# A change to a kernel

A Trainium2 kernel in Tile. Each change is traced through the code before it is run; then its result is given, and at the end why.

## The inputs

From the reference program:

~~~python
D_MODEL = 1024
BATCH = 1
SEQ = 512
DEPTH = 2
GRID_W = 64
NUM_MIXERS = 2
HEAD_DIM = 64
MIX_WIDTH = D_MODEL
A_HEADS = MIX_WIDTH // HEAD_DIM
A_WIN_ROWS = 8
A_WIN_COLS = 16
B_Q_HEADS = MIX_WIDTH // HEAD_DIM
B_KV_HEADS = 4
B_QBLK = 128
ROPE_THETA = 10000.0
ROPE_SECTION = HEAD_DIM // 2
PLE_DIM = 256
NORM_EPS = 1e-6
DEPTH_2 = 1
NSA_HEADS = 8
NSA_KV = 2
NSA_REP = NSA_HEADS // NSA_KV
RWKV_HEADS = 8
NSA_WIDTH = NSA_HEADS * HEAD_DIM
RWKV_WIDTH = RWKV_HEADS * HEAD_DIM
MIX_WIDTH_2 = NSA_WIDTH + RWKV_WIDTH
KV_WIDTH = NSA_KV * HEAD_DIM
ROPE_DIM = HEAD_DIM // 4
ROPE_THETA_2 = 500000.0
CMP_BLOCK = 32
CMP_STRIDE = 16
CMP_HIDDEN = 256
SEL_BLOCK = 64
SEL_TOPK = 8
WINDOW = 512
Q_BLOCK = 128
DECAY_RANK = 64
ICLR_RANK = 64
RWKV_SHIFT_WIDTH = 3 * RWKV_WIDTH + DECAY_RANK + ICLR_RANK
IN_SIZES = (NSA_WIDTH, KV_WIDTH, KV_WIDTH, KV_WIDTH, KV_WIDTH, KV_WIDTH, KV_WIDTH,
            3 * NSA_HEADS, NSA_WIDTH, RWKV_SHIFT_WIDTH, RWKV_WIDTH)
RMS_EPS = 1e-6
def setup_inputs(seed=0):
    out = dict(first_inputs(seed))
    for name, value in second_inputs(seed + 1).items():
        if name != "x":
            out[name + "_2"] = value
    return out
def setup_inputs(seed=0):
    import zlib
    import numpy as np
    out = dict(_drawn_inputs(seed))
    spreads = {}
    factors = {'norm_g': 5.456,
     'a_rpb': 6.865,
     'b_q_norm': 8.0,
     'b_k_norm': 8.0,
     'ple_norm_g': 12.869,
     'cmp_pos_k_2': 8.0,
     'cmp_w1_k_2': 3.064,
     'cmp_w2_k_2': 2.768,
     'cmp_pos_v_2': 5.071,
     'decay_up_2': 8.0,
     'k_k_2': 21.249,
     'gn_w_2': 2.815,
     'gn_b_2': 7.459}
    for name, (base, spread) in spreads.items():
        noise = np.random.default_rng([zlib.crc32(name.encode()), seed]).standard_normal(out[name].shape)
        drawn = base * np.exp(spread * noise) if base else spread * noise
        out[name] = __import__('jax').numpy.asarray(drawn.astype(out[name].dtype))
    for name, factor in factors.items():
        out[name] = (out[name] * factor).astype(out[name].dtype)
    return out
~~~

## The kernel

This version passes the check below. Parts that the changes do not touch are left out, as marked.

~~~python
import math
from contextlib import ExitStack
import numpy as np
import concourse.bass as bass
import concourse.tile as tile
from concourse import mybir
from concourse._compat import with_exitstack
F32 = mybir.dt.float32
F32R = mybir.dt.float32r
I32 = mybir.dt.int32
AF = mybir.ActivationFunctionType
OP = mybir.AluOpType
AX = mybir.AxisListType
S = 512
D = 1024
KT = 8
TT = 4
P = 128
HD = 64
UNIT = 1024
NEG = -1.0e30
EPS = 1e-6
def weight_units():
    units = {}
    def cols(key, w, c0):
        units[key] = (w, [(kt, c0) for kt in range(KT)], 128)
# ... lines 27 to 46 left out
        for hf in range(2):
            for j in range(4):
                block(("wo", l, hf, j), wo, 2 * j, 2, 512 * hf, 512)
        for hf in range(2):
# ... lines 51 to 55 left out
    for hh in range(2):
# ... lines 57 to 72 left out
    for hf in range(2):
# ... lines 74 to 76 left out
UNITS = weight_units()
# ... lines 78 to 98 left out
class Net:
    def __init__(self, ctx, tc, a):
# ... lines 101 to 103 left out
        self.small = ctx.enter_context(tc.tile_pool(name="small", bufs=3))
# ... lines 105 to 107 left out
    def fetch(self, *keys):
        nc = self.nc
        for key in keys:
            if key in self.w:
                continue
            _, ks, n = UNITS[key]
            nk = len(ks)
            raw = self.raw_unit(key)
# ... lines 116 to 126 left out
    def raw_unit(self, key):
        _, ks, n = UNITS[key]
        m = len(ks) * n
        raw = self.turn("wraw").tile([P, UNIT], F32, name="wraw")
# ... lines 131 to 134 left out
    def banks(self, ctx, name, side=None, **tags):
        pool = ctx.enter_context(self.tc.tile_pool(name=name, bufs=1, space=bass.MemoryType.PSUM, side=side, reuse_waits="tile"))
# ... lines 137 to 141 left out
    def cols(self, key, act):
        return next(self.cols_parts(key, act, 1))
# ... lines 144 to 148 left out
        ps = self.bank("mm")
# ... lines 150 to 156 left out
    def rows(self, ps, units, act, t, k0=0):
# ... lines 158 to 213 left out
    def gain(self, pool, name, row, bufs=2):
# ... lines 215 to 219 left out
    def gain_banks(self, pool, name, row):
# ... lines 221 to 223 left out
        one = pool.tile([1, P], F32, name="ones", bufs=1)
        nc.vector.memset(one, 1.0)
        banks = [self.bank("sc") for _ in range(2)]
        for hf, ps in enumerate(banks):
            nc.tensor.matmul(ps, lhsT=one, rhs=g[:, 512 * hf:512 * hf + 512], start=True, stop=True)
        return Columns(banks)
    def act_tile(self, pool, n, dt=F32R):
        return pool.tile([P, KT, S], dt, name="act%d" % n)
    def half_tile(self, n, dt=F32):
        return self.act2.tile([P, 2048], dt, name="half%d" % n)
# ... lines 234 to 239 left out
    def rstd(self, stats, t):
        nc = self.nc
        ms = self.small.tile([P, 1], F32, name="ms")
        nc.vector.tensor_scalar(ms, stats[:, t, 0, 0:1], stats[:, t, 0, 1:2], D * EPS, op0=OP.add, op1=OP.add)
        return self.rsqrt(ms, 1, half_log=5)[:, 0:1]
# ... lines 245 to 248 left out
        for hf in range(2):
# ... lines 250 to 260 left out
    def natural(self, act):
        out = self.new_act()
        nc = self.nc
        engines = iter(TT * (nc.vector.tensor_copy, nc.vector.tensor_copy, nc.scalar.copy, nc.scalar.copy))
        for t in range(TT):
            for a, o in zip(act, out):
                for ks in (slice(0, 4), slice(4, 8)):
                    next(engines)(o[:, ks].rearrange("p k (r c) -> p k r c", r=8)[:, :, :, 16 * t:16 * t + 16],
                                               a[:, ks, t * P:t * P + P].rearrange("p k (c r) -> p k r c", r=8))
        return out
# ... lines 271 to 293 left out
    def ple(self, l, act, pool, pT):
        nc = self.nc
        def ahead(hf):
# ... lines 297 to 299 left out
            for t in range(TT):
                pps = self.bank("sc")
                self.rows(pps, pu, pT, t)
                pp = pool.tile([P, 512], F32, name="pp", bufs=4)
# ... lines 304 to 306 left out
        for hf in range(2):
# ... lines 308 to 310 left out
            for t in range(TT):
                pp = pps[t]
                ps = self.bank("mm")
                self.rows(ps, us, act, t)
                th = pool.tile([P, 512], F32, name="th", bufs=2)
# ... lines 316 to 321 left out
    def load_p(self, l, pool):
        nc = self.nc
        raw = pool.tile([P, 2, S], F32, name="p_raw", bufs=1)
        nc.scalar.dma_start(out=raw, in_=self.a["pT"][l])
        hi = pool.tile([P, 2, S], F32R, name="p_hi", bufs=1)
        lo = pool.tile([P, 2, S], F32R, name="p_lo", bufs=1)
        self.split(hi, lo, raw)
        return hi, lo
    def silu2(self, pool, ps, name, bufs=2):
        nc = self.nc
        g = pool.tile([P, 512], F32, name=name, bufs=4 if name == "st2" else bufs)
        nc.scalar.activation(g, ps, AF.Tanh, scale=0.5)
        nc.vector.scalar_tensor_tensor(g, g, 1.0, ps, op0=OP.add, op1=OP.mult)
        return g
    def padded(self, pool, name, n, cols=S, zero=None):
        tiles = [pool.tile([P, 2, cols], F32R, name="%s%d" % (name, j), bufs=1) for j in range(n)]
        for t in tiles:
            for e in range(2):
                (zero or self.nc.gpsimd.memset)(t[64 - 64 * e:128 - 64 * e, e].bitcast(F32), 0.0)
        return tiles
    def mixer_a(self, act, oT, pool):
        nc = self.nc
        Kls = self.padded(pool, "a_Kl", 2)
        for qd in range(4):
# ... lines 346 to 348 left out
            for tp in range(2):
                ps = self.bank("mm").rearrange("p (t n) -> p t n", t=2)
                for j in range(2):
                    self.rows(ps[:, j], us, act, 2 * tp + j)
                pv = ps.rearrange("p t (h d) -> p (t h) d", h=4)
                vv = V[:, 2 * tp:2 * tp + 2].rearrange("p t h n -> p (t h) n")
                self.split(vv[:, :, 0:64], vv[:, :, 64:128], pv)
            for i in (2 * qd, 2 * qd + 1):
                ps = self.cols(("a_q", i), act)
                Q = pool.tile([P, 2, S], F32R, name="a_Q", bufs=2)
                for e in range(2):
                    d, o = slice(64 * e, 64 * e + 64), slice(64 - 64 * e, 128 - 64 * e)
                    nc.scalar.mul(Q[d, e], ps[d], 0.125)
                    nc.vector.scalar_tensor_tensor(Q[o, e], ps[d], 0.125, Q[d, e].bitcast(F32), op0=OP.mult, op1=OP.subtract)
                ps = self.cols(("a_k", i), act)
                Kh = pool.tile([P, 2, S], F32R, name="a_Kh", bufs=2)
                Kl = Kls[i % 2]
                for e in range(2):
                    d, o = slice(64 * e, 64 * e + 64), slice(64 - 64 * e, 128 - 64 * e)
                    nc.scalar.copy(Kh[d, e], ps[d])
                    nc.scalar.copy(Kh[o, e], ps[d])
                    nc.vector.tensor_sub(Kl[d, e], ps[d], Kh[d, e].bitcast(F32))
                ps = self.cols(("a_g", i), act)
                g = self.silu2(pool, ps, "a_gate")
                sm = pool.tile([P, S], F32, name="a_sum", bufs=2)
# ... lines 374 to 379 left out
    def a_head(self, pool, Q, Kh, Kl, bias, V, e, out):
        nc = self.nc
        d, o = slice(64 * e, 64 * e + 64), slice(64 - 64 * e, 128 - 64 * e)
# ... lines 383 to 385 left out
        for b in range(4):
# ... lines 387 to 397 left out
            mn = self.small.tile([P, 1], F32, name="a_mn")
            nc.vector.tensor_tensor_reduce(out=w, in0=ps, in1=bias[:, (0, 1, 1, 2)[b]], scale=-1.0, scalar=3e38,
                                           op0=OP.add, op1=OP.min, accum_out=mn)
            den = self.small.tile([P, 1], F32, name="a_den")
            nc.scalar.activation(w, w, AF.Exp, bias=mn, scale=-1.0, accum_out=den)
            rd = self.small.tile([P, 1], F32, name="a_rd")
# ... lines 404 to 419 left out
        nc.scalar.copy(out[d], U[o])
        nc.vector.tensor_tensor(out[d], U[d], out[d], op=OP.add)
    def rope_tables(self, keep, pool, name, scale):
# ... lines 423 to 427 left out
        nc.sync.dma_start(out=g[:, 0], in_=bass.AP(tensor=src.tensor, offset=src.offset, ap=[[0, P], [1, HD]]))
        for hf in range(2):
            nc.sync.dma_start(out=g[:, 1].rearrange("p (s h f) -> p s h f", s=2, h=2)[:, :, hf],
                              in_=bass.AP(tensor=src.tensor, offset=src.offset + 16 - 16 * hf, ap=[[0, P], [32, 2], [1, 16]]))
# ... lines 432 to 439 left out
    def qk_rows(self, pool, us, act, tabs, evac, bank="mm"):
# ... lines 441 to 446 left out
        for tp in range(2):
            ps = self.bank(bank)
            for j in range(2):
                self.rows(ps[:, 256 * j:256 * j + 256], us, act, 2 * tp + j)
                if j == 0 and not early:
                    yield None
            sq = scr("b_scr")
            nc.scalar.activation(sq, ps, AF.Square)
            ss = self.small.tile([P, 8], F32, name="b_ss")
# ... lines 456 to 461 left out
            ts = slice(2 * tp, 2 * tp + 2)
# ... lines 463 to 466 left out
            for tt in range(2):
                for hf in range(2):
                    vw = lambda ap: ap.rearrange("p (h s f e) -> p h s f e", h=4, s=2, f=2)
                    sv = s[:, 2 * tp + tt].rearrange("p (s f e) -> p s f e", s=2, f=2)[:, :, hf]
                    E.tensor_tensor(vw(t2[:, 256 * tt:256 * tt + 256])[:, :, :, hf],
                                            vw(qn[:, 256 * tt:256 * tt + 256])[:, :, :, 1 - hf],
                                            sv[:, None].to_broadcast([P, 4, 2, 16]), op=OP.mult)
            rv = rot[:, ts].rearrange("p t n -> p (t n)")
            nc.vector.tensor_tensor(rv, rv, t2, op=OP.add)
            yield tp
        for pr in range(2):
# ... lines 478 to 481 left out
            yield 2 + pr
    def mixer_b(self, act, oT, pool, last):
        nc = self.nc
        hs = lambda e: slice(64 * e, 64 * e + 64)
# ... lines 486 to 488 left out
        Kh = pool.tile([P, 4, S], F32R, name="b_Kh", bufs=1)
        Kl = self.padded(pool, "b_Kl", 2)
        def put_k(pr, ps):
            for e in range(2):
                k = 2 * pr + e
                nc.scalar.copy(Kh[hs(e), k], ps[hs(e)])
                nc.scalar.copy(Kh[hs(1 - e), k], ps[hs(e)])
# ... lines 496 to 498 left out
        for tp in self.qk_rows(pool, us, act, tk, put_k, "u"):
            if tp > 1:
                continue
            ps = self.bank("mm")
            for j in range(2):
                self.rows(ps[:, 256 * j:256 * j + 256], uv, act, 2 * tp + j)
            vv = V[:, 2 * tp:2 * tp + 2].rearrange("p t h n -> p (t h) n")
            self.split(vv[:, :, 0:64], vv[:, :, 64:128], ps.rearrange("p (h d) -> p h d", d=HD))
        def group(g, Q, gates):
# ... lines 508 to 511 left out
            def put_q(pr, ps):
                for e in range(2):
                    q = pool.tile([P, S], F32R, name="b_Q", bufs=5)
                    nc.scalar.copy(q[hs(gp)], ps[hs(e)])
                    nc.vector.tensor_sub(q[hs(1 - gp)], ps[hs(e)], q[hs(gp)].bitcast(F32))
                    Q.append(q)
            for n in self.qk_rows(pool, us, act, tq, put_q, "sc" if g == 0 else "mm"):
                if n is not None and n > 1:
                    for ps in self.cols_parts(("b_g", 2 * g + n - 2), act, 1 if g == 0 else 2):
                        if ps is None:
                            yield
                    gate = pool.tile([P, S], F32, name="b_gate", bufs=2)
                    nc.scalar.activation(gate, ps, AF.Tanh, scale=0.5)
                    nc.vector.scalar_tensor_tensor(gate, gate, 1.0, ps, op0=OP.add, op1=OP.mult)
                    gates.append(gate)
                yield
        Q, gates = [], []
        for _ in group(0, Q, gates):
            pass
        for g in range(4):
            Qn, gn = [], []
            fill = group(g + 1, Qn, gn) if g < 3 else last
            for pr in range(2):
                i = 2 * g + pr
                for bp in range(2):
                    U = self.bank("u").rearrange("p (b e q) -> p b e q", b=2, e=2)
                    for bb in range(2):
                        if (pr, bp, bb) != (0, 0, 0):
                            next(fill, None)
                        self.b_block(pool, Q[2 * pr:2 * pr + 2], Kh[:, g], Kl[g // 2][:, g % 2], V[:, :, g], 2 * bp + bb, U[:, bb])
                    sm = pool.tile([P, 2, P], F32, name="b_sum", bufs=2)
                    for e in range(2):
                        nc.scalar.copy(sm[hs(e)], U[hs(1 - e), :, e])
                        nc.vector.tensor_tensor(sm[hs(e)], U[hs(e), :, e], sm[hs(e)], op=OP.add)
                    sv = sm.rearrange("p b q -> p (b q)")
                    cs = slice(256 * bp, 256 * bp + 256)
                    nc.gpsimd.tensor_tensor(sv, sv, gates[pr][:, cs], op=OP.mult)
                    self.split(oT[0][:, i, cs], oT[1][:, i, cs], sv, eng_lo=self.pool_sub)
            for _ in fill if g < 3 else ():
                pass
            Q, gates = Qn, gn
    def b_block(self, pool, Q, Kh, Kl, V, b, U):
        nc = self.nc
        Pt = []
        for e in range(2):
# ... lines 557 to 559 left out
            mn = self.small.tile([P, 1], F32, name="b_mn")
            nc.vector.tensor_reduce(mn, ps, axis=AX.X, op=OP.max, negate=True)
            pt = pool.tile([P, S], F32, name="b_P", bufs=6)
            den = self.small.tile([P, 1], F32, name="b_den")
            nc.scalar.activation(pt, ps, AF.Exp, bias=mn, scale=1.0, accum_out=den)
            rd = self.small.tile([P, 1], F32, name="b_rd")
# ... lines 566 to 582 left out
    def bcast(self, pool, name, off, n, tag=None, bufs=1):
        t = pool.tile([P, n], F32, name=tag or name, bufs=bufs)
        src = self.a[name]
        self.nc.sync.dma_start(out=t, in_=bass.AP(tensor=src.tensor, offset=src.offset + off, ap=[[0, P], [1, n]]))
# ... lines 587 to 592 left out
    def middle_norm(self, pool, act, g2, xf, t, stats):
        nc = self.nc
        m = self.small.tile([P, 2], F32, name="mid_m")
# ... lines 596 to 602 left out
        for hf in range(2):
            c = slice(512 * hf, 512 * hf + 512)
            nc.vector.scalar_tensor_tensor(h[:, c], xs[:, c], r[:, 1:2], g2[:, c], op0=OP.mult, op1=OP.mult)
        nc.scalar.mul(xs, xs, r[:, 0:1])
        o = bass.AP(tensor=xf.tensor, offset=xf.offset + 16 * t * D, ap=[[D, 16], [64 * D, 8], [1, D]])
        nc.sync.dma_start(out=o, in_=xs)
        self.transposed(act, h, t)
    def group_rows(self, keys, act, tp, n=256):
        ps = self.bank("mm")
        for j in range(2):
            self.rows(ps[:, 256 * j:256 * j + 256], keys, act, 2 * tp + j)
        return ps
    def rwkv_consts(self, pool):
        nc = self.nc
        for name, shape, n in (("tri", [P, 3, P], 384), ("ind", [P, 2], 2)):
            raw = pool.tile([P, 768], F32, name="rkv", bufs=4)[:, :n]
            nc.sync.dma_start(out=raw, in_=self.a[name].rearrange("p a n -> p (a n)") if n > 2 else self.a[name])
# ... lines 620 to 630 stand in the diff
        t_ = lambda shape, n: pool.tile(shape, F32, name=n, bufs=1)
        return {"GC": t_([P, 4, 8], "GC"), "bonus": t_([P, TT, 8], "bonus"),
                "kw": kw.rearrange("p (t h j n) -> p t h j n", t=4, h=8, j=2),
                "q": self.half_tile(0).rearrange("p (t r n) -> p t r n", t=4, r=4),
# ... lines 635 to 660 stand in the diff
                nc.scalar.dma_start(out=self.d_low[j, t], in_=th)
    def rwkv_mu(self, pool, hh, n0, n1, name):
        mu = pool.tile([P, n1 - n0, 256], F32, name=name, bufs=1)
        src = self.a["shift_mu"]
        self.nc.sync.dma_start(out=mu, in_=bass.AP(tensor=src.tensor, offset=src.offset + 512 * n0 + 256 * hh, ap=[[0, P], [512, n1 - n0], [1, 256]]))
        return mu
    def rwkv_proj(self, act, hh, names, mu, stage):
        nc = self.nc
        for name in names:
            n = "rkv".index(name)
            keys = [("r_" + name, hh, j) for j in range(2)]
            self.fetch(*keys)
            us = [self.w.pop(k) for k in keys]
            for tp in range(2):
                ps = self.group_rows(us, act, tp)
                r = stage(n, tp)
                p2 = ps.rearrange("p (t n) -> p t n", t=2)
                m = mu[:, names.index(name), None, :].to_broadcast([P, 2, 256])
# ... lines 679 to 697 stand in the diff
    def blocks(self, d, i=0, n=P):
        return bass.AP(tensor=d.tensor, offset=d.offset + 4128 * i, ap=[[4128, n], [P, 32], [1, 32]])
    def head_rows(self, d, t, h0, n):
        return bass.AP(tensor=d.tensor, offset=d.offset + (8 * t + h0) * 129 * P, ap=[[P, P], [129 * P, n], [1, P]])
    def rwkv_local(self, pool, hh, t, par, st):
        nc = self.nc
        tmp = lambda: pool.tile([P, 256], F32, name="rt", bufs=13)
        heads = lambda ap: ap.rearrange("p (h d) -> p h d", d=HD)
        V = nc.vector
        G = nc.gpsimd
        cs = slice(256 * hh, 256 * hh + 256)
        low = pool.tile([P, 2, 256], F32, name="low", bufs=2)
        nc.sync.dma_start(out=low, in_=self.d_low[:, t, :, cs].rearrange("j p n -> p j n"))
        raw = pool.tile([P, 3, 256], F32, name="rkv", bufs=4)
        x = pool.tile([P, 3, 256], F32, name="rkv", bufs=4)
        for o, dst, d in zip((1, 0), (raw, x), self.d_raw[hh]):
# ... lines 714 to 716 left out
        V.tensor_tensor(x, x, raw, op=OP.add)
        r, k, v = (x[:, n] for n in range(3))
        nc.sync.dma_start(out=self.d_v[t, :, cs], in_=v)
        G.tensor_tensor(kr, k, par["k_k"], op=OP.mult)
        G.tensor_tensor(km, a1, par["k_a"], op=OP.mult)
# ... lines 722 to 724 left out
        ss = self.small.tile([P, 8], F32, name="l_ss")
# ... lines 726 to 737 left out
        def expo(ps, sign=1.0):
# ... lines 739 to 748 left out
        for pr in range(2):
            o = pb[:, 256 + 2 * pr:258 + 2 * pr]
            w = slice(128 * pr, 128 * pr + 128)
# ... lines 752 to 754 left out
        nc.scalar.activation(st["GC"][:, 2 * hh:2 * hh + 2, 2 * t:2 * t + 2], pb[:, 256:260].rearrange("p (r c) -> p r c", r=2), AF.Exp)
# ... lines 756 to 759 left out
        nc.scalar.copy(st["kw"][:, t, 4 * hh:4 * hh + 4, 0], heads(kr))
        V.tensor_tensor(e1, e1, r, op=OP.mult)
        ps = self.bank("x")
# ... lines 763 to 768 left out
        nc.scalar.copy(st["q"][:, t, 2 * hh:2 * hh + 2], ps[:, 256:512].rearrange("p (r n) -> p r n", r=2))
# ... lines 770 to 772 left out
        ps = self.bank("x")
# ... lines 774 to 779 left out
        for pr in range(2):
            pair = [self.bank("x") for _ in range(2)]
            for j in range(2):
                for i, (lt, rt) in enumerate(((Th, Xh), (Th, Xl), (Tl, Xh))):
                    for e in range(2):
                        d = slice(64 * e, 64 * e + 64)
                        nc.tensor.matmul(pair[e][:, 256 * j:256 * j + 256], lhsT=lt[d, j, pr], rhs=rt[d, :, pr], start=i == 0, stop=i == 2,
                                         skip_group_check=True)
            for e, ps in enumerate(pair):
# ... lines 789 to 794 left out
                d = slice(64 * e, 64 * e + 64)
                nc.tensor.matmul(ps[:, 64:192], lhsT=v[:, P * pr:P * pr + P], rhs=am[:, P:256], start=True, stop=True, skip_group_check=True)
                nc.scalar.copy(st["kw"][:, t, 4 * hh + h, 1], ps[:, 0:64])
                nc.scalar.copy(y0[d, pr], ps[d, 64:192])
        nc.sync.dma_start(out=self.head_rows(self.d_a, t, 4 * hh, 4), in_=ab[:, :, 0])
        for c in range(2):
            w = slice(64 * c, 64 * c + 64)
            nc.sync.dma_start(out=self.d_aq[t, w, 4 * hh:4 * hh + 4], in_=ab[w, :, 1, w])
# ... lines 803 to 810 left out
        G.tensor_tensor(sq, sq, par["r_k"], op=OP.mult)
        V.tensor_reduce(st["bonus"][:, t, 4 * hh:4 * hh + 4], heads(sq), axis=AX.X, op=OP.add)
    def rwkv_triangles(self, pool):
        nc = self.nc
        A = pool.tile([P, 32, 32], F32, name="big4", bufs=3)
        nc.scalar.dma_start(out=A, in_=self.blocks(self.d_a))
        T = pool.tile([P, 32, 32], F32, name="big4", bufs=3)
        nc.vector.memset(T, 0.0)
        nc.vector.memset(T.rearrange("p a b -> p (a b)")[:, 0:1024:33], 1.0)
        return A, T
    def rwkv_solve(self, pool, A, T):
        nc = self.nc
        for s in range(31):
            for j0, j1 in ((0, min(s + 1, 8)), (8, s + 1)):
                if j1 <= j0:
                    continue
                n, w = j1 - j0, 31 - s
                o = pool.tile([P, S], F32, name="KT", bufs=2)[:, :n * w].rearrange("p (j t) -> p j t", j=n)
                tv = T[:, j0:j1, s + 1:]
# ... lines 830 to 835 stand in the diff
    def rwkv_loads(self, pool, t):
        nc = self.nc
        KB, VU = ([pool.tile([P, S], F32, name=n, bufs=b) for _ in range(2)] for n, b in (("KB", 4), ("VU", 4)))
        for b in range(2):
            w, o = slice(64 * b, 64 * b + 64), slice(64 - 64 * b, 128 - 64 * b)
            nc.sync.dma_start(out=KB[b][w], in_=self.d_kb[t, 0, w])
            nc.sync.dma_start(out=KB[b][o], in_=self.d_kb[t, 1, w])
            nc.sync.dma_start(out=VU[b][o], in_=self.d_v[t, w])
        E = pool.tile([P, 8, P], F32, name="big4", bufs=3)
        nc.sync.dma_start(out=E, in_=self.head_rows(self.d_a, t, 0, 8))
        for c in range(4):
            w = slice(32 * c, 32 * c + 32)
            nc.gpsimd.memset(E[w, :, w], 0.0)
        return KB, VU, E
    def rwkv_applied(self, pool, t, st, E):
        nc = self.nc
        T = pool.tile([P, 8, P], F32, name="big4", bufs=3)
        nc.scalar.dma_start(out=T, in_=self.head_rows(self.d_t, t, 0, 8))
# ... lines 854 to 862 left out
        for hh in range(2):
            hs = slice(4 * hh, 4 * hh + 4)
            z = pool.tile([P, 4, 2, HD], F32, name="z", bufs=3)
            nc.scalar.copy(flat(z), apply(T[:, hs], st["kw"][:, t, hs]))
            z2 = pool.tile([P, 4, 2, HD], F32, name="z", bufs=3)
            nc.scalar.copy(flat(z2), apply(E[:, hs], z))
# ... lines 869 to 871 left out
        ps = self.bank("ch").rearrange("p (r n) -> p r n", r=4)
# ... lines 873 to 875 left out
        nc.scalar.copy(KT, ps)
# ... lines 877 to 882 left out
    def rwkv_chain(self, pool, t, s, st, KB, VU, U, KT):
        nc = self.nc
        V, G = nc.vector, nc.gpsimd
        at = lambda e: slice(64 * e, 64 * e + 64)
# ... lines 887 to 905 left out
    def rwkv_gates(self, pool, act):
        nc = self.nc
        for hh in range(2):
            keys = [("r_g", hh, j) for j in range(2)]
            self.fetch(*keys)
            us = [self.w.pop(k) for k in keys]
            for tp in range(2):
                ps = self.group_rows(us, act, tp)
                g = self.silu2(pool, ps, "st2")
                nc.sync.dma_start(out=self.d_rgate[2 * tp:2 * tp + 2, :, 256 * hh:256 * hh + 256].rearrange("t p n -> p t n"),
                                  in_=g.rearrange("p (t n) -> p t n", t=2))
            yield hh
    def rwkv_out(self, pool, t, par, st, s, VU):
        nc = self.nc
        V, G = nc.vector, nc.gpsimd
        at = lambda e: slice(64 * e, 64 * e + 64)
        heads = lambda ap: ap.rearrange("p (h d) -> p h d", d=HD)
        spread = lambda ap: ap.unsqueeze(2).to_broadcast([P, 8, HD])
        tmp = lambda: pool.tile([P, S], F32, name="ct", bufs=2)
# ... lines 925 to 937 left out
        ps = self.bank("ch")
# ... lines 939 to 942 left out
        ss = self.small.tile([P, 8], F32, name="l_ss")
# ... lines 944 to 946 left out
        y = pool.tile([P, S], F32, name="r_y", bufs=1)
# ... lines 948 to 967 left out
    def nsa_keys(self, keep, pool, act, st):
        nc = self.nc
        hs = lambda e: slice(64 * e, 64 * e + 64)
# ... lines 971 to 974 left out
        for n in ("s", "w"):
# ... lines 976 to 980 left out
            for t in range(TT):
# ... lines 982 to 984 left out
                nc.scalar.copy(kx[:, t], ps[:, 0:P])
                vv = V[:, t]
                self.split(vv[:, :, 0:64], vv[:, :, 64:128], ps[:, P:256].rearrange("p (g d) -> p g d", g=2))
                if n == "w":
                    nc.scalar.activation(gl[:, t], ps[:, 256:280], AF.Tanh, scale=0.5)
                yield
# ... lines 991 to 994 left out
            Kh = keep.tile([P, 2, S], F32R, name="n_Kh" + n, bufs=1)
            Kl, = self.padded(keep, "n_Kl" + n, 1)
            for g in range(2):
                nc.scalar.copy(Kh[hs(g), g], ps[hs(g)])
                nc.scalar.copy(Kh[hs(1 - g), g], ps[hs(g)])
# ... lines 1000 to 1003 left out
    def nsa_blocks(self, pool, act, rst):
        nc = self.nc
        hs = lambda e: slice(64 * e, 64 * e + 64)
        for n in ("k", "v"):
            pos = self.pos[n]
            ps = self.cols(("n_%sc" % n,), act)
# ... lines 1010 to 1014 left out
    def nsa_compress(self, keep, pool, rst, st):
        nc = self.nc
        hs = lambda e: slice(64 * e, 64 * e + 64)
        for n in ("k", "v"):
            X = rst["X"]["kv".index(n)]
            ps = self.bank("cu")
            for j in range(4):
                if j:
                    yield
# ... lines 1024 to 1029 left out
            th = pool.tile([P, 124], F32, name="n_th", bufs=1)
            nc.scalar.activation(th, ps[:, :124], AF.Tanh, scale=0.5)
            hid = pool.tile([P, 2, 2, 32], F32, name="n_hid", bufs=1)
            nc.vector.memset(hid, 0.0)
            for nt in range(2):
                nc.vector.scalar_tensor_tensor(hid[:, nt, :, 0:31], th[:, 62 * nt:62 * nt + 62].rearrange("p (g c) -> p g c", g=2), 1.0,
                                               ps[:, 62 * nt:62 * nt + 62].rearrange("p (g c) -> p g c", g=2), op0=OP.add, op1=OP.mult)
            w2 = pool.tile([P, 2, HD], F32, name="n_w2", bufs=1)
            nc.sync.dma_start(out=w2, in_=self.a["cmp_w2_" + n].rearrange("(k p) d -> p k d", p=P))
            ps = self.bank("cu")
            if n == "k":
# ... lines 1041 to 1046 left out
                nc.scalar.mul(Kh[0:64], o, 0.5)
                nc.scalar.mul(Kh[64:128], o, 0.5)
# ... lines 1049 to 1051 left out
            else:
# ... lines 1053 to 1058 left out
                nc.scalar.mul(V[:, :, 0:64], o, 0.5)
                nc.vector.scalar_tensor_tensor(V[:, :, 64:128], o, 0.5, V[:, :, 0:64].bitcast(F32), op0=OP.mult, op1=OP.subtract)
                st["cv"] = V
    def nsa_queries(self, pool, q, g, tp, out, done=None):
        nc = self.nc
        hs = lambda e: slice(64 * e, 64 * e + 64)
        ps = self.bank("mm").rearrange("p (r n) -> p r n", r=2)
# ... lines 1066 to 1068 left out
        for e in range(2):
            o = out(e)
            nc.scalar.copy(o[hs(g)], ps[hs(e)])
# ... lines 1072 to 1074 left out
    def nsa_rows(self, keep, pool, act, rst, st):
# ... lines 1076 to 1078 left out
        for g in range(2):
# ... lines 1080 to 1083 left out
            for tp in range(2):
                ps = self.group_rows(us, act, tp)
                q = pool.tile([P, 2, 256], F32, name="st2", bufs=4)
                nc.scalar.mul(q.rearrange("p t n -> p (t n)"), ps, 0.125)
                qs.append(q)
                yield
            if g == 1:
                self.nsa_scores(keep, pool, 0, rst["Qc"], st)
            halves = [slice(256 * tp, 256 * tp + 256) for tp in range(2)]
            for tp in range(2):
                self.nsa_queries(pool, qs[tp], g, tp, lambda e: rst["Qc"][:, e, :, halves[tp]])
                self.rope16(pool, qs[tp], 4, 2 * tp)
            yield
            for pr in range(2):
                gate = self.silu2(pool, self.cols(("n_g", 2 * g + pr), act), "st2")
                nc.sync.dma_start(out=self.d_ngate[2 * g + pr], in_=gate)
                yield
# ... lines 1101 to 1103 left out
    def nsa_scores(self, keep, pool, g, Qc, st):
# ... lines 1105 to 1107 left out
        ps = self.bank("mm").rearrange("p (b h c) -> p b h c", b=4, h=4)
# ... lines 1109 to 1116 left out
        small = lambda n: pool.tile([P, 16], F32, name=n, bufs=1)
        mx, den, rd = small("n_mx"), small("n_den"), small("n_rd")
        nc.vector.tensor_tensor(pc, ps, wide(0), op=OP.add)
# ... lines 1120 to 1129 left out
    def nsa_group(self, pool, mix, Qr, g, st):
        nc = self.nc
        hs = lambda e: slice(64 * e, 64 * e + 64)
# ... lines 1133 to 1136 left out
        for pr in range(2):
            i = 2 * g + pr
            gate = pool.tile([P, S], F32, name="n_gate", bufs=2)
            nc.sync.dma_start(out=gate, in_=self.d_ngate[i])
            for bp in range(2):
# ... lines 1142 to 1145 left out
                for e in range(2):
                    nc.scalar.copy(sm[hs(e)], U[hs(1 - e), :, e])
                    nc.vector.tensor_tensor(sm[hs(e)], U[hs(e), :, e], sm[hs(e)], op=OP.add)
                sv = sm.rearrange("p b q -> p (b q)")
                cs = slice(256 * bp, 256 * bp + 256)
                nc.gpsimd.tensor_tensor(sv, sv, gate[:, cs], op=OP.mult)
                self.split(mix[:, i, cs], mix[:, 4 + i, cs], sv, eng_lo=self.pool_sub)
                yield 2 * pr + bp
# ... lines 1154 to 1159 left out
        ps = self.bank("tr").rearrange("p (b q) -> p b q", b=TT)
# ... lines 1161 to 1165 left out
    def nsa_block(self, pool, Q, cmp, g, pr, b, st, U):
# ... lines 1167 to 1170 left out
        for j, br in enumerate(("s", "w")):
            Kh, Kl, _ = st[br]
            for e in range(2):
# ... lines 1174 to 1178 left out
                w = pool.tile([P, S], F32, name="n_P", bufs=8)[:, :n]
                mn = self.small.tile([P, 1], F32, name="b_mn")
                nc.vector.tensor_tensor_reduce(out=w, in0=ps[:, :n], in1=self.causal[:, S - n:S], scale=-1.0, scalar=3e38,
                                               op0=OP.add, op1=OP.min, accum_out=mn)
                den = self.small.tile([P, 1], F32, name="b_den")
                nc.scalar.activation(w, w, AF.Exp, bias=mn, scale=-1.0, accum_out=den)
                rd = self.small.tile([P, 1], F32, name="b_rd")
# ... lines 1186 to 1206 left out
    def final(self, pool, mix, xf, out):
        nc = self.nc
        x = []
        for hf in range(2):
# ... lines 1211 to 1214 left out
        for hf, js in ((0, (2, 3)), (1, (2, 3)), (0, (0, 1)), (1, (0, 1))):
# ... lines 1216 to 1227 left out
        for t in (0, 1, 2, 3):
# ... lines 1229 to 1234 left out
            for c in range(2):
                w = slice(512 * c, 512 * c + 512)
# ... lines 1237 to 1239 left out
                else:
                    nc.gpsimd.tensor_tensor(xs, xs, self.g_final[:, w], op=OP.mult)
                    nc.scalar.mul(xs, xs, r)
                nc.sync.dma_start(out=out[t * P:(t + 1) * P, w], in_=xs)
@with_exitstack
def tile_net(ctx: ExitStack, tc: tile.TileContext, a, out, stop=None):
    nc = tc.nc
    N = Net(ctx, tc, a)
    N.act, N.act2 = (ctx.enter_context(tc.tile_pool(name=n, bufs=1)) for n in ("act", "act2"))
    open_pool = lambda name, n=2, side=None: tc.tile_pool(name=name, bufs=n, side=side, reuse_waits="tile")
    N.n_act = 0
    wctx = ctx.enter_context(ExitStack())
    wraw, wpool = (wctx.enter_context(open_pool(n, b)) for n, b in (("wraw", 2), ("wpool", 3)))
    N.pos = {n: N.consts.tile([P, 16], F32, name="n_pos" + n) for n in ("k", "v")}
    xf = N.dram.tile([S, D], F32, name="xf")
# ... lines 1255 to 1258 left out
    N.d_low, N.d_v = d_("d_low", 2, TT, P, S), d_("d_v", TT, P, S)
    N.d_raw = [[d_("d_raw%d%d" % (hh, j), 513, 768) for j in range(2)] for hh in range(2)]
    N.d_aq, N.d_y0 = d_("d_aq", TT, P, 8, HD), d_("d_y0", TT, P, S)
    N.d_kb = d_("d_kb", TT, 2, P, S)
    N.d_a, N.d_t = d_("d_a", 32, 129, P), d_("d_t", 32, 129, P)
    N.d_rgate, N.d_og = d_("d_rgate", TT, P, S), d_("d_og", TT, P, S)
    N.d_qr, N.d_ngate = d_("d_qr", 2, 2, P, 2, S), d_("d_ngate", 4, P, S)
    with ExitStack() as blk:
        N.banks(blk, "psum1", mm=2, sc=2, tr=2, u=2)
        more = [blk.enter_context(open_pool(n, b)) for n, b in (("wraw1", 1), ("wpool1", 2))]
        N.wraw, N.wpool = 2 * [wraw] + 1 * [more[0]], 3 * [wpool] + 2 * [more[1]]
        xpool = blk.enter_context(open_pool("xpool", 1))
        N.x = xpool.tile([P, TT, D], F32, name="x")
        load_x = lambda t, c: nc.sync.dma_start(out=N.x[:, t, c], in_=a["x"][t * P:(t + 1) * P, c])
        with open_pool("n0") as pool:
            act = N.new_act()
            for hf in range(2):
                load_x(0, slice(512 * hf, 512 * hf + 512))
# ... lines 1277 to 1279 left out
            load_x(1, slice(0, D))
            N.fetch(("a_v", 0, 1))
            load_x(2, slice(0, D))
            load_x(3, slice(0, D))
# ... lines 1284 to 1291 left out
        for l in range(2):
            oT = N.new_act()
            with open_pool("pm%d" % l) as pool:
# ... lines 1295 to 1297 left out
                else:
                    N.mixer_b(act, oT, pool, (next(first, None) for _ in range(5)))
# ... lines 1300 to 1302 left out
            with open_pool("pn%d" % l) as pool:
# ... lines 1304 to 1306 left out
                for _ in first:
# ... lines 1308 to 1311 left out
                if l == 1:
                    zero = pool.tile([P, D], F32, name="hn", bufs=2)
                    nc.vector.memset(zero[0:1], 0.0)
                    for hh in range(2):
                        nc.sync.dma_start(out=N.d_raw[hh][1][0:1], in_=zero[0:1, :768])
# ... lines 1317 to 1323 left out
                act2 = None
                if l == 0:
                    g = N.gain(pool, "norm_g", 1)
                else:
                    g1, g2 = N.gain(pool, "final_norm_g", 0), N.gain(pool, "norm_g_2", 0)
                stats = N.new_stats()
                for hf, t in N.ple(l, act, pool, pT):
                    if stop == "x%db" % l:
                        continue
                    if l == 0:
# ... lines 1334 to 1339 stand in the diff
                        if act2 is None:
                            act2 = N.new_act()
                        if l == 0:
                            N.norm(pool, act2, g, t, stats)
                        else:
                            N.middle_norm(pool, act2, g2, xf, t, stats)
                if stop == "x%db" % l:
# ... lines 1347 to 1355 stand in the diff
        keep = blk.enter_context(open_pool("keep", 1, side="right"))
        late = blk.enter_context(ExitStack())
        with ExitStack() as st1:
            N.banks(st1, "psum2", mm=3)
            N.tags["cu"] = N.tags["mm"]
            pool = st1.enter_context(open_pool("st1"))
            N.wraw, N.wpool = [wraw], [wpool]
            with open_pool("loc", side="right") as loc, ExitStack() as lps:
                N.banks(lps, "psuml", side="right", xa=1, x=4)
                N.rwkv_consts(loc)
                def stage(n, tp):
                    return [pool.tile([P, 2, 256], F32, name="st2", bufs=4) for _ in range(2)]
                N.rwkv_proj(act, 1, "kv", N.rwkv_mu(loc, 1, 1, 3, "mu"), stage)
                act = N.natural(act)
                st = N.rwkv_state(N.consts)
                N.lo = nc.gpsimd
                for hh in range(2):
                    par = N.rwkv_params(loc, hh)
                    for t in range(TT):
                        N.rwkv_local(loc, hh, t, par, st)
            chn = late.enter_context(open_pool("chn", side="right"))
# ... lines 1377 to 1383 stand in the diff
            nc.sync.dma_start(out=N.centre, in_=a["centre"])
            def chain(ld, s):
                ku = N.rwkv_applied(chn, 0, st, ld[2])
                yield
                for t in range(TT):
                    (KB, VU, _), now = ld, ku
                    if t + 1 < TT:
                        ld = N.rwkv_loads(chn, t + 1)
                        ku = N.rwkv_applied(chn, t + 1, st, ld[2])
                    N.rwkv_chain(chn, t, s, st, KB, VU, *now)
                    used.append(VU)
                    yield
# ... lines 1396 to 1398 left out
            def products():
                N.nsa_blocks(pool, act, st)
                cmp = N.nsa_compress(keep, pool, st, ns)
                for _ in N.nsa_keys(keep, pool, act, ns):
                    next(cmp, None)
                    yield
                for _ in cmp:
                    pass
                for _ in N.rwkv_gates(pool, act):
                    yield
                for _ in N.nsa_rows(keep, pool, act, st, ns):
                    yield
                N.nsa_scores(keep, pool, 1, st["Qc"], ns)
                yield
            steps = chain(ld, s)
            outs = (N.rwkv_out(chn, t, par, st, s, used[t]) for t in range(TT))
            at = iter(((10, 1), (14, 1), (14, 0), (14, 1), (21, 0), (21, 1), (100, 0), (100, 1), (102, 0)))
            nxt = next(at)
            def tail(n):
                nonlocal nxt
                while nxt is not None and nxt[0] <= n:
# ... lines 1420 to 1425 stand in the diff
        Qr = N.act_tile(N.act, 1).rearrange("p (g e r) n -> p g e r n", g=2, e=2)
        with open_pool("st2") as pool, ExitStack() as st2:
            N.banks(st2, "psum3", sc=2, tr=2, u=1)
            N.causal = pool.tile([P, S], F32, name="causal", bufs=1)
            nc.sync.dma_start(out=N.causal, in_=a["causal"])
            for g in range(2):
                for n in N.nsa_group(pool, mixn, Qr[:, g], g, ns):
                    if g == 0:
                        tail(100 + n)
                    if g == 0 and n == 3:
# ... lines 1436 to 1442 left out
            mixr = N.act_tile(N.act2, 0)
            for t in range(TT):
                og, rg = (fin.tile([P, S], F32, name=n, bufs=2) for n in ("og", "rg"))
# ... lines 1446 to 1451 left out
                ts = slice(t * P, t * P + P)
# ... lines 1453 to 1455 left out
def host_extra(a, src, o):
    one = lambda n: np.ascontiguousarray(a[n + "_2"][0])
    src["w_in_2"], src["w_out_2"] = a["w_in_2"][0], a["w_out_2"][0]
    for n in ("k", "v"):
        src["cmp_w1_" + n] = a["cmp_w1_%s_2" % n][0].reshape(2, 16, HD, 256).transpose(1, 0, 2, 3).reshape(2048, 256)
        o["cmp_pos_" + n] = np.ascontiguousarray(a["cmp_pos_%s_2" % n][0].reshape(2, 16, HD).transpose(0, 2, 1).reshape(P, 16))
        o["cmp_w2_" + n] = one("cmp_w2_" + n)
    for n in ("shift_mu", "decay_w0", "decay_up", "iclr_a0", "iclr_up", "k_k", "k_a", "r_k", "gn_w", "gn_b"):
        o[n] = one(n)
# ... lines 1465 to 1472 left out
    o["causal"] = np.concatenate([np.zeros((P, S - P)), np.where(t <= s, 0.0, NEG)], 1).astype(np.float32)
# ... lines 1474 to 1477 left out
    ang = np.arange(S, dtype=np.float32)[:, None] * inv
    rope = np.stack([np.cos(ang), np.sin(ang)]).astype(np.float32).reshape(2, TT, P, 8).transpose(2, 0, 1, 3)
    o["rope_n"] = np.ascontiguousarray(rope)
def host_arrays(i):
# ... lines 1482 to 1493 left out
    tok = np.arange(S)
    perm = (tok % 8) * 64 + tok // 8
    o["x"] = np.ascontiguousarray(a["x"][0][perm])
    pT = a["p"][:, 0][:, perm].transpose(0, 2, 1).reshape(2, 2, P, S).transpose(0, 2, 1, 3)
# ... lines 1498 to 1512 left out
def bias_layout(rpb):
    i, r = np.arange(P) // 8, np.arange(P) % 8
    j, kr = np.arange(256) // 8, np.arange(256) % 8
    out = np.full((16, 3, P, 256), NEG, np.float32)
# ... lines 1517 to 1523 left out
def kernel(**inputs):
# ... lines 1525 to 1529 left out
    out = nc.dram_tensor("out", (S, D), F32, kind="ExternalOutput").ap()
# ... lines 1531 to 1533 left out
    return r.results[0]["out"].reshape(1, S, D)
~~~

## The check

Each version is built for the chip and then run in the instruction-level simulator with its race detector on. The run must end, and the outputs must be finite and agree with the reference within bounds. A version can fail by a data race, a semaphore race, a deadlock, NaN or inf, wrong values, a read of memory that it has not written, or a refusal by the build. The simulator fills memory that was never written with NaN and refuses most reads of bytes that still belong to an earlier tile. Tile gives a tile its slot at its first write; tiles of one tag take their slots in the order in which the code first writes them, while other ready work may be reordered; a deadlock over slots is found when the kernel is built.

## Change 1, to the kernel above

~~~diff
--- before.py
+++ after.py
@@ -620,11 +620,13 @@
             r = pool.tile(shape, F32R, name=name, bufs=1)
             nc.vector.tensor_copy(r.rearrange("p a n -> p (a n)") if n > 2 else r, raw)
             setattr(self, name + "_r", r)
-        zero = pool.tile([P, 768], F32, name="rkv", bufs=4)
-        nc.vector.memset(zero, 0.0)
+    def zero_inverses(self, pool):
+        nc = self.nc
+        zero = pool.tile([P, 512], F32, name="zero", bufs=1)
+        nc.gpsimd.memset(zero, 0.0)
         for t in range(TT):
             for h in range(2):
-                nc.sync.dma_start(out=self.head_rows(self.d_t, t, 4 * h, 4), in_=zero[:, :512].rearrange("p (h n) -> p h n", h=4))
+                nc.sync.dma_start(out=self.head_rows(self.d_t, t, 4 * h, 4), in_=zero.rearrange("p (h n) -> p h n", h=4))
     def rwkv_state(self, pool):
         kw = self.act_tile(self.act2, 0, F32).rearrange("p k n -> p (k n)")
         xs = self.half_tile(1)
@@ -635,26 +637,32 @@
                 "X": [xs[:, 992 * j:992 * j + 992].rearrange("p (l g c) -> p l g c", l=16, g=2) for j in range(2)]}
     def rwkv_lowrank(self, buf, act):
         nc = self.nc
-        ps = self.cols(("r_wa",), act)
-        raw, d = buf[:, 0], buf[:, 1]
-        nc.scalar.copy(raw.rearrange("p (r t c) -> p t c r", r=8, t=TT), ps.rearrange("p (t c r) -> p t c r", t=TT, r=8))
         mu = self.small.tile([P, 1], F32, name="wa_mu", bufs=1)
         nc.sync.dma_start(out=mu, in_=bass.AP(tensor=self.a["shift_mu"].tensor, offset=self.a["shift_mu"].offset + 1536,
                                               ap=[[1, P], [1, 1]]))
-        nc.vector.tensor_sub(d[:, 1:], raw[:, :S - 1], raw[:, 1:])
-        nc.vector.tensor_scalar(d[:, 0:1], raw[:, 0:1], -1.0, None, op0=OP.mult)
-        nc.vector.scalar_tensor_tensor(d, d, mu, raw, op0=OP.mult, op1=OP.add)
+        rest = self.small.tile([P, 1], F32, name="wa_rest", bufs=1)
+        nc.vector.tensor_scalar(rest, mu, -1.0, 1.0, op0=OP.mult, op1=OP.add)
+        ms = []
         for j, (up, row) in enumerate((("decay_up", "decay_w0"), ("iclr_up", "iclr_a0"))):
+            m, one = buf[:, 3 + 2 * j], 64 - 64 * j
+            nc.gpsimd.memset(m[64 - 64 * j:128 - 64 * j], 0.0)
+            nc.sync.dma_start(out=m[64 * j:64 * j + 64], in_=self.a[up])
+            nc.sync.dma_start(out=m[one:one + 1], in_=bass.AP(tensor=self.a[row].tensor, offset=self.a[row].offset, ap=[[S, 1], [1, S]]))
+            l = buf[:, 2 + 2 * j]
+            nc.gpsimd.memset(l[64 - 64 * j:128 - 64 * j], 0.0)
+            nc.gpsimd.memset(l[one:one + 1], 1.0)
+        ps = self.cols(("r_wa",), act)
+        d = buf[:, 0]
+        nc.scalar.mul(d, ps, rest)
+        nc.vector.scalar_tensor_tensor(d[:, 1:], ps[:, :S - 1], mu, d[:, 1:], op0=OP.mult, op1=OP.add)
+        for j in range(2):
             l, m = buf[:, 2 + 2 * j], buf[:, 3 + 2 * j]
-            nc.scalar.activation(l[0:64], d[64 * j:64 * j + 64], AF.Tanh if j == 0 else AF.Copy)
-            nc.vector.memset(l[64:65], 1.0)
-            nc.sync.dma_start(out=m[0:64], in_=self.a[up])
-            nc.sync.dma_start(out=m[64:65], in_=bass.AP(tensor=self.a[row].tensor, offset=self.a[row].offset,
-                                                        ap=[[S, 1], [1, S]]))
+            w = slice(64 * j, 64 * j + 64)
+            nc.scalar.activation(l[w], d[w], AF.Tanh if j == 0 else AF.Copy)
             for t in range(TT):
                 ps = self.bank("sc")
-                nc.tensor.matmul(ps, lhsT=l[0:65, t * P:t * P + P], rhs=m[0:65], start=True, stop=True)
-                th = buf[:, 6 + t % 2]
+                nc.tensor.matmul(ps, lhsT=l[:, t * P:t * P + P], rhs=m, start=True, stop=True)
+                th = buf[:, (1, 6, 7)[(4 * j + t) % 3]]
                 nc.scalar.activation(th, ps, AF.Tanh, scale=0.5)
                 c = -0.5 * math.exp(-0.5) if j == 0 else 0.5
                 nc.vector.tensor_scalar(th, th, c, -abs(c), op0=OP.mult, op1=OP.add)
@@ -679,19 +687,11 @@
                 nc.scalar.copy(r[0], p2)
                 nc.vector.tensor_tensor(r[1], p2, m, op=OP.mult)
                 nc.gpsimd.tensor_tensor(r[0], r[0], r[1], op=OP.subtract)
-                for t in range(2 * hh):
+                for t in range(2):
                     for d, a in zip(self.d_raw[hh], r):
-                        o = bass.AP(tensor=d.tensor, offset=d.offset + (1 + 16 * (2 * tp + t)) * 768 + 256 * n, ap=[[768, 16], [64 * 768, 8], [1, 256]])
+                        o = (1 + (16, P)[hh] * (2 * tp + t)) * 768 + 256 * n
+                        o = bass.AP(tensor=d.tensor, offset=d.offset + o, ap=[[[768, 16], [64 * 768, 8]], [[768, P]]][hh] + [[1, 256]])
                         nc.sync.dma_start(out=o, in_=a[:, t])
-    def rwkv_proj_first(self, act, mu):
-        raw = [self.act_tile(self.act, j, F32).rearrange("p k n -> p (k n)") for j in range(2)]
-        full = [a[:, :TT * 768].rearrange("p (t n) -> p t n", t=TT) for a in raw]
-        self.rwkv_proj(act, 0, "rkv", mu, lambda n, tp: [a[:, 2 * tp:2 * tp + 2, 256 * n:256 * n + 256] for a in full])
-        for t in range(TT):
-            for d, a in zip(self.d_raw[0], full):
-                o = bass.AP(tensor=d.tensor, offset=d.offset + (1 + 16 * t) * 768, ap=[[768, 16], [64 * 768, 8], [1, 768]])
-                self.nc.sync.dma_start(out=o, in_=a[:, t])
-        return [a[:, TT * 768:].rearrange("p (a t n) -> p a t n", a=2, t=2) for a in raw]
     def rwkv_params(self, pool, hh):
         par = {n: self.bcast(pool, n, 256 * hh, 256) for n in ("k_k", "k_a", "r_k")}
         return par
@@ -830,6 +830,7 @@
                 nc.vector.tensor_tensor(o, T[:, j0:j1, s:s + 1].to_broadcast([P, n, w]), A[:, s:s + 1, s + 1:].to_broadcast([P, n, w]),
                                         op=OP.mult)
                 nc.vector.tensor_tensor(tv, tv, o, op=OP.subtract)
+            yield
         for t in range(TT):
             w = slice(32 * t, 32 * t + 32)
             nc.scalar.dma_start(out=self.blocks(self.d_t, 32 * t, 32), in_=T[w])
@@ -1334,6 +1335,8 @@
                         N.stats_half(pool, stats, hf, t)
                         if hf == 0 and t > 1:
                             ropes[t - 2][1]()
+                        if (hf, t) == (1, 0):
+                            N.zero_inverses(pool)
                     else:
                         N.middle_half(pool, stats, g1, hf, t)
                     if hf == 1:
@@ -1347,9 +1350,11 @@
                     return dump()
                 act = act2
                 if l == 1:
-                    rest = N.rwkv_proj_first(act, N.rwkv_mu(pool, 0, 0, 3, "mu0"))
+                    ring = lambda n, tp: [pool.tile([P, 512], F32, name="pp", bufs=4).rearrange("p (t n) -> p t n", t=2) for _ in range(2)]
+                    N.rwkv_proj(act, 0, "rkv", N.rwkv_mu(pool, 0, 0, 3, "mu0"), ring)
+                    act = N.natural(act)
                     N.rwkv_lowrank(pool.tile([P, 8, S], F32, name="low", bufs=1), act)
-                    N.rwkv_proj(act, 1, "r", N.rwkv_mu(pool, 1, 0, 1, "mu1"), lambda n, tp: [a[:, tp] for a in rest])
+                    N.rwkv_proj(act, 1, "r", N.rwkv_mu(pool, 1, 0, 1, "mu1"), ring)
         if stop == "xf":
             return dump()
     with ExitStack() as blk:
@@ -1377,7 +1382,7 @@
             N.banks(late, "psumc", side="right", ch=2, cs=1)
             sv = N.rwkv_triangles(chn)
             ld = N.rwkv_loads(chn, 0)
-            N.rwkv_solve(chn, *sv)
+            solve = N.rwkv_solve(chn, *sv)
             par = {n: N.bcast(chn, n, 0, S) for n in ("gn_w", "gn_b")}
             s = N.rwkv_states(chn)
             N.centre = chn.tile([P, P], F32, name="centre", bufs=1)
@@ -1420,6 +1425,8 @@
                     next(steps if nxt[1] else outs, None)
                     nxt = next(at, None)
             for n, _ in enumerate(products()):
+                for _ in range(4 if n < 9 else 0):
+                    next(solve, None)
                 tail(n)
         wctx.close()
         mixn = N.act_tile(N.act, 0)
~~~

### Trace

1. The diff, in order.
 - `rwkv_consts` loses its zero fill; new `zero_inverses(pool)` writes a [P,512] tile "zero" on GpSimd and eight DMAs into `d_t`.
 - `rwkv_lowrank`: `act` is taken in natural order. Slots of `buf`: 0 for d, 2..5 for l and m, 1, 6, 7 for th. New tiny tile "wa_rest". The matmul now has K=128.
 - `rwkv_proj`: DMAs for both halves. The row layout is the 16×8 pattern for hh=0 and plain P rows for hh=1.
 - `rwkv_proj_first` is removed; it used the `act` pool's tags act0 and act1.
 - `rwkv_solve` becomes a generator with 31 yields.
 - `N.zero_inverses(pool)` is called at l=0, (hf,t)=(1,0).
 - At l=1: `rwkv_proj` for half 0 through tag "pp", then `act = N.natural(act)`, then lowrank, then r of half 1.
 - `solve` is advanced by four steps per product while n<9.

2. `zero_inverses`. `head_rows(self.d_t, t, 4*h, 4)` spans [P, 4, P]; the tile is viewed as [P, 4, 128] from 512 columns, so the shapes agree. (t,h) runs (0,0) to (3,1), blocks 0..31. `d_t` is created before the first block opens. The solve's writes to `d_t` come later in code, and Tile tracks the overlap. GpSimd writing SBUF is legal. This closes.

3. `rwkv_lowrank`. Is every row of l and m written now that K is 128?
 For j=0: `m[64:128]` is zeroed, rows 0..63 come from DMA, and row 64 comes from the bias DMA; l has rows 64..127 zeroed, row 64 set to 1.0, and rows 0..63 from Tanh.
 For j=1: rows 0..63 are zeroed, row 0 takes the bias or 1.0, and rows 64..127 are the data.
 All 128 rows are covered. The memset-then-DMA overlap on one row is within one tile, so Tile orders it.

4. The shift arithmetic. Old: d = mu·(prev − raw) + raw. New: d = ps·(1−mu), then columns 1..511 gain `ps[:, :S-1]`·mu. Column 0 is raw·(1−mu), as before (−raw·mu + raw). This is equal if columns are in token order, and the first `natural` provides that. The scalar operand `rest` is a [P,1] fp32. th slots by (4j+t)%3: j=0 gives 1,6,7,1; j=1 gives 6,7,1,6. None touches 0 or 2..5. This closes.

5. `rwkv_proj` rows. hh=0 runs before `natural`: offset 1+16·(2tp+t), strides 768 and 64·768. Position i = 128t+8c+r goes to row 1+64r+16t+c, where 64r+16t+c is the token of `perm`. hh=1 runs after it: row 1+128·(2tp+t)+p, plain. The "kv" call in the st1 block also receives the natural `act`, which agrees. The ring takes two "pp" tiles per tp out of four; they are released after their DMAs. This closes.

6. `solve`. Nine products give 4·9 = 36 calls. 31 yields plus a 32nd call reach the tail that writes `d_t`, by n=7. The chain's first step is due at n=10. Nothing reads `d_t` before its write in code. This closes.

7. Which `natural` calls now exist? One is new, in the l=1 branch. The st1 block, between the hunks, still has `act = N.natural(act)` after `N.rwkv_proj(act, 1, "kv", ...)`. The hunk headers confirm that nothing is removed there: the offset is +5 after the hunk at 1347 and +5 at 1377. So `natural` is applied twice.

8. Values. One application sends i to 64·(i%8) + i//8, which is 64·i mod 511. Twice is 64² = 4096 = 8·511+8, thus 8·i mod 511, not the identity. `rwkv_gates`, `nsa_keys` and the other products would see permuted tokens. Wrong values would follow if the run got that far.

9. Where does the second output live? `new_act` is left out, but the passing code confines it. The removed `rwkv_proj_first` wrote `act` pool tiles act0 and act1 from matmuls reading the l=1 `act`; with bufs=1 that `act` could not stand there, so it was in `act2`. After the one old `natural`, `rwkv_state` took `act2` tags act0, half0 and half1 while the product stage still read `act`; so that output was in the `act` pool. The calls alternate between the two. Now the first `natural` moves `act2` → `act`, and the second moves `act` → `act2`. Writing `act` again is not possible either, since its slots hold the source the copies are reading.

10. Does the second output meet `rwkv_state`? Yes: `kw = self.act_tile(self.act2, 0, F32)`, `half_tile(1)` and `half_tile(0)` follow at once, bufs=1. `natural` works in k slices 0..3 and 4..7, and a half tile is [P,2048] = 4·512, so the low part of an `act2` activation fits half0 and half1 exactly. `kw` waits for the new activation's act0 to be released, and X (half1) for its half1. Release follows the last reader, which lies in `rwkv_gates` and `nsa_rows`, later in the code.

11. Can the readers run first? `nsa_blocks` reads `act` into tag "mm" and is to fill X in half1. `nsa_compress` takes `self.bank("cu")`, and `N.tags["cu"] = N.tags["mm"]`, so its bank is of the same tag; its first matmul needs X. Tiles of one tag are first written in code order, so the banks of `rwkv_gates` and `nsa_rows` come after that matmul. The chain: X waits for release of half1; release waits for the gates' matmuls; their banks wait for compress; compress waits for X. It is a cycle, over slots, found when the kernel is built.

12. Remaining place: "wa_rest" is one float per partition, and "zero" is 2 KiB in a pool whose total cannot be formed.

13. Forecast: the doubled `act = N.natural(act)` is the fault. It places a long-lived activation on the slots of `kw` and X and is expected to close a slot cycle at build; the permuted values of step 8 come second, should `new_act` differ from the inference of steps 9 and 10.

Verdict before the run: it deadlocks (chance of passing: 4 in 100).

### Result

The version deadlocked.

~~~text
DeadlockException: Deadlock detected!
Tile n_hid_10881 (needed by I-10882, InstMemset from kernel.py::1034) is waiting for a slot of tag 'n_hid' (without tag= or offset=, a tile's tag is its name) of pool 'st1' (bufs=1); all of that tag's slots are held by n_hid_10617.
Tile n_w2_10885 (needed by I-10886, InstDMACopy from kernel.py::1039) is waiting for a slot of tag 'n_w2' (without tag= or offset=, a tile's tag is its name) of pool 'st1' (bufs=1); all of that tag's slots are held by n_w2_10621.
Tile k_k_9660 (needed by I-9661, InstDMACopy from kernel.py::586) is waiting for a slot of tag 'k_k' (without tag= or offset=, a tile's tag is its name) of pool 'loc' (bufs=1); all of that tag's slots are held by k_k_9038.
Tile k_a_9662 (needed by I-9663, InstDMACopy from kernel.py::586) is waiting for a slot of tag 'k_a' (without tag= or offset=, a tile's tag is its name) of pool 'loc' (bufs=1); all of that tag's slots are held by k_a_9040.
Tile r_k_9664 (needed by I-9665, InstDMACopy from kernel.py::586) is waiting for a slot of tag 'r_k' (without tag= or offset=, a tile's tag is its name) of pool 'loc' (bufs=1); all of that tag's slots are held by r_k_9042.
Tile act0_9033 (needed by I-9103, InstTensorCopy from kernel.py::760) is waiting for a slot of tag 'act0' (without tag= or offset=, a tile's tag is its name) of pool 'act2' (bufs=1); all of that tag's slots are held by act0_9016.
Tile half0_9037 (needed by I-9116, InstTensorCopy from kernel.py::769) is waiting for a slot of tag 'half0' (without tag= or offset=, a tile's tag is its name) of pool 'act2' (bufs=1); all of that tag's slots are held by half0_9014.
Tile rkv_9509 (needed by I-9511, InstDMACopy from kernel.py::714) is waiting for a slot of tag 'rkv' (without tag= or offset=, a tile's tag is its name) of pool 'loc' (bufs=4); all of that tag's slots are held by rkv_9047, rkv_9201, rkv_9355, rkv_9508.
[cut]
~~~

## Trying a fix

Steps 7 and 9 to 11 found this. The second `act = N.natural(act)` leaves `act0_9016` and `half0_9014` holding pool 'act2', where `act0_9033` and `half0_9037` of `rwkv_state` wait; `n_hid_10617` and `k_k_9038` likely hang behind them. The message is cut. One call must go, the later one.

~~~diff
--- before.py
+++ after.py
@@ -1372,5 +1372,4 @@
                     return [pool.tile([P, 2, 256], F32, name="st2", bufs=4) for _ in range(2)]
                 N.rwkv_proj(act, 1, "kv", N.rwkv_mu(loc, 1, 1, 3, "mu"), stage)
-                act = N.natural(act)
                 st = N.rwkv_state(N.consts)
                 N.lo = nc.gpsimd
~~~

With one `natural`, the surviving activation lies in the `act` pool in token order, which `rwkv_lowrank`, the plain rows of half 1 and the products all expect. The last readers of the `act2` source precede `rwkv_state`, so its slots come free. The solve finishes at n=7, before the chain at n=10. What remains is the space of "zero" and the "pp" ring, and any second fault in left-out lines; both look small. Chance of passing: 86 in 100.

The patched version passed the check.

The pass confirms that a single reordering is enough for the check: the build orders every tile and the values agree. It does not test the token permutation apart from the slots, and the patched version was not run on a chip. The patch cures the fault and gives up no part of the change. That `n_hid` and `k_k` hang behind the `act2` slots stays an inference, partly over left-out lines.

## Why change 1 failed

The rule comes from the check above: a tile takes its slot at its first write, and tiles of one tag are first written in code order. A slot with one buffer comes free only after the last reader of its holder, so a reader that cannot start before the next tile on that slot closes a cycle.

Before the change the later `natural` was the only printed call, and its output likely lay in pool `act`, off the tags that `rwkv_state` takes.

On a chip. The build stops while the instructions are being ordered, so no program exists and nothing reaches a chip.

The trace in hindsight. The verdict of a deadlock was right. Steps 7 and 10 decided it and hold: the second `natural` survives, and its output sits on the slots of `kw`. Step 9 rested on the left-out `new_act`; the printed tile names support its placing of the output in `act2`. Step 11's cycle through `X` and half1 rests partly on left-out lines and is only supported by the `n_hid` and `n_w2` waits. The second fault, tokens permuted twice (step 8), never showed in a run, since the build stopped first; the patched version lacks it, because the deleted line is its cause too.

To carry over. When a change moves a reordering copy earlier, check that the old call is removed, and check which single-slot tags the extra copy's output takes and whether its readers come after the next tiles on those tags.
